# A change to a kernel

A Trainium2 kernel in Tile. Each change is traced through the code before it is run; then its result is given, and at the end why.

## The inputs

From the reference program:

~~~python
D_MODEL = 1024
BATCH = 1
SEQ = 256
DEPTH = 2
GRID_W = 64
CTX_LEN = 256
N_EVEN = (DEPTH + 1) // 2
N_ODD = DEPTH // 2
HEAD_DIM = 64
ATTN_HEADS = (D_MODEL // 2) // HEAD_DIM
ATTN_KV_HEADS = ATTN_HEADS // 4
ATTN_GROUP = ATTN_HEADS // ATTN_KV_HEADS
WINDOW = 128
ATTN_BLOCK = 128
ROPE_BASE = 10000.0
HGRN_EXPAND = 128
HGRN_WIDTH = D_MODEL // 2
HGRN_HEADS = HGRN_WIDTH // HGRN_EXPAND
HGRN_DK = HGRN_EXPAND
HGRN_DV = HGRN_EXPAND
CHUNK = 64
RET_HEADS = 4
RET_DK = D_MODEL // RET_HEADS
RET_DV = 2 * RET_DK
RET_BASE = 10000.0
FFN_HIDDEN = -(-8 * D_MODEL // (3 * 256)) * 256
A_Q = ATTN_HEADS * HEAD_DIM
A_KV = ATTN_KV_HEADS * HEAD_DIM
EVEN_PARTS = (('a_q', A_Q), ('a_k', A_KV), ('a_v', A_KV), ('b_q', HGRN_WIDTH), ('b_ff', HGRN_WIDTH),
              ('b_fb', HGRN_WIDTH), ('b_i', HGRN_WIDTH), ('b_g', HGRN_WIDTH))
EVEN_IN = A_Q + 2 * A_KV + 5 * HGRN_WIDTH
EVEN_OUT = A_Q + HGRN_HEADS * HGRN_DV
ODD_OUT = RET_HEADS * RET_DV
EPS = 1e-6
DN_HEADS = 8
def setup_inputs(seed=0):
    out = dict(first_inputs(seed))
    for name, value in second_inputs(seed + 1).items():
        if name != "x":
            out[name + "_2"] = value
    return out
def setup_inputs(seed=0):
    import zlib
    import numpy as np
    out = dict(_drawn_inputs(seed))
    spreads = {}
    factors = {'norm_g': 4.031,
     'attn_qk_norm_g': 8.0,
     'attn_sink': 8.0,
     'hgrn_out_norm_g': 8.0,
     'hgrn_lb': 8.0,
     'norm_mix_2': 4.818,
     'dn_norm_2': 7.643,
     'swa_q_norm_2': 8.0,
     'swa_k_norm_2': 8.0,
     'swa_sinks_2': 3.885,
     'norm_ffn_2': 3.041,
     'ffn_conv_b_2': 5.245}
    for name, (base, spread) in spreads.items():
        noise = np.random.default_rng([zlib.crc32(name.encode()), seed]).standard_normal(out[name].shape)
        drawn = base * np.exp(spread * noise) if base else spread * noise
        out[name] = jnp.asarray(drawn.astype(out[name].dtype))
    for name, factor in factors.items():
        out[name] = (out[name] * factor).astype(out[name].dtype)
    return out
~~~

## The kernel

This version passes the check below. Parts that the changes do not touch are left out, as marked.

~~~python
from contextlib import ExitStack, contextmanager
import numpy as np
import concourse.bass as bass
import concourse.tile as tile
from concourse import mybir
from concourse.ap import AP
from concourse._compat import with_exitstack
F32 = mybir.dt.float32
F32R = mybir.dt.float32r
I32 = mybir.dt.int32
AF = mybir.ActivationFunctionType
ALU = mybir.AluOpType
AX = mybir.AxisListType
PSUM = bass.MemoryType.PSUM
P = 128
D = 1024
NEG = -1.0e30
EPS = 1e-6
FFH = 2816
NFB = FFH // P
def _consts():
    c = {}
# ... lines 23 to 38 left out
    c["rmask"] = f(np.tile((np.arange(512) % 64 != 0)[None], (P, 1)))
# ... lines 40 to 43 left out
    for tb in range(2):
# ... lines 45 to 48 left out
    c["pinv"] = np.tile(pinv[None], (P, 1))
    groups = {"even": [k for k in c if k in ("rmask",) or k[:4] in ("acos", "asin")],
              "lev": [k for k in c if k.startswith("lev")]}
    groups["main"] = [k for k in c if not any(k in g for g in groups.values())]
    cols, arrs = {}, {}
    for g, names in groups.items():
        off = 0
        for k in names:
            cols[k] = (off, off + c[k].shape[1])
            off += c[k].shape[1]
        arrs[g] = np.ascontiguousarray(np.concatenate([c[k] for k in names], 1).astype(np.float32))
# ... lines 60 to 77 left out
_COLS, _ARRS = _consts()
def _rev(ap):
    dims = [list(d) for d in ap.ap]
    s, n = dims[-1]
    dims[-1] = [-s, n]
    return AP(ap.tensor, ap.offset + s * (n - 1), dims)
class Net:
    def __init__(self, ctx, tc, I, out):
        self.ctx, self.tc, self.nc, self.I, self.out = ctx, tc, tc.nc, I, out
        self.n = 0
        e = ctx.enter_context
        self.cp = e(tc.tile_pool(name="cp", bufs=1, reuse_waits="tile"))
        self.wp = e(tc.tile_pool(name="wp", bufs=2))
        self.st = e(tc.tile_pool(name="st", bufs=4))
        self.mpool = e(tc.tile_pool(name="mp", bufs=1, reuse_waits="tile"))
        self.gran, self.pool_every = 0, 4
    def t(self, pool, shape, dtype=F32, tag=None, bufs=None):
        self.n += 1
        kw = {} if bufs is None else {"bufs": bufs}
        return pool.tile(list(shape), dtype, tag=tag or f"u{self.n}", name=f"{tag or 'u'}_{self.n}", **kw)
    @contextmanager
    def psum(self, **banks):
        assert sum(banks.values()) == 8
        self.n += 1
        self.banks = banks
        with self.tc.tile_pool(name=f"ps{self.n}", bufs=1, space=PSUM, reuse_waits="tile") as self.ps:
            for tag in ("acc", "mod", "rc", "sm"):
                if tag in banks:
                    self.bank(tag)
            yield
    def bank(self, tag):
        if tag not in self.banks:
            tag = "acc" if tag == "mod" else "sm"
        return self.t(self.ps, [P, 512], tag=tag, bufs=self.banks[tag])
    def acc(self):
        return self.bank("acc")
    def sm(self):
        return self.bank("sm")
    def rc(self):
        return self.bank("rc")
    def sw(self):
        return self.bank("mod")
    def col(self, w=1, tag="col"):
        return self.t(self.st, [P, w], tag=f"{tag}{w}", bufs=8 if w == 1 else 3)
    def const(self, pool, group):
        a = _ARRS[group]
        ct = self.t(pool, a.shape, I32 if a.dtype == np.int32 else F32, tag=f"k_{group}", bufs=1)
        self.nc.sync.dma_start(ct, self.I[f"k_{group}"])
        return ct
    def c(self, name, group=None):
        a, b = _COLS[name]
        return (self.cmain if group is None else group)[:, a:b]
    def rsqrt(self, ss, w, scale):
        v = self.col(w, "rv")
        self.nc.gpsimd.tensor_scalar(v, ss, scale, EPS, ALU.mult, ALU.add)
        r = self.col(w, "rr")
        self.nc.gpsimd.tensor_tensor(r, v, self.neghalf[:, 0:w], ALU.pow)
        return r
    def split(self, hi, lo, src, lo_eng=None):
        self.nc.scalar.copy(hi, src)
        (lo_eng or self.nc.vector).tensor_tensor(lo, src, hi.bitcast(F32), ALU.subtract)
# ... lines 139 to 141 left out
        raw = v(self.t(self.wp, [P, 1024], tag="raw", bufs=4))
# ... lines 143 to 151 left out
    def mm3(self, out, ah, al, bh, bl, start, stop):
        mm = self.nc.tensor.matmul
        mm(out, lhsT=ah, rhs=bh, start=start, stop=False)
        mm(out, lhsT=ah, rhs=bl, start=False, stop=False)
        mm(out, lhsT=al, rhs=bh, start=False, stop=stop)
    def proj_tm(self, h, tbs, w, c0, cw, evac, rows=None, kbs=None, tail=0):
        kbs = list(range(w.shape[0] // P)) if kbs is None else list(kbs)
        per = min(len(kbs), 1024 // cw)
        outer = tail * per >= len(kbs)
        accs = {} if outer else {tb: self.acc() for tb in tbs}
        k0s = list(range(0, len(kbs), per))
        def load(k0):
            ks = kbs[k0:k0 + per]
            if rows is not None:
                srcs = rows(ks, c0, cw)
            else:
                s = w[ks[0] * P:(ks[-1] + 1) * P, c0:c0 + cw].rearrange("(k p) n -> p k n", p=P)
                srcs = [(0, P, 0, len(ks), s)]
            wh, wl = self.wload(srcs, len(ks), cw)
            return [(k, wh[:, j, :], wl[:, j, :]) for j, k in enumerate(ks)]
        def mul(tb, n, k, wh, wl):
            hh, hl = h(k)
            s = slice(n * P, n * P + P)
            self.mm3(accs[tb][:, :cw], hh[:, s], hl[:, s], wh, wl, k == kbs[0], k == kbs[-1])
        cut = len(k0s) - tail
        for k0 in k0s[:cut]:
            for kw in load(k0):
                for n, tb in enumerate(tbs):
                    mul(tb, n, *kw)
        last = [kw for k0 in k0s[cut:] for kw in load(k0)]
        for n, tb in enumerate(tbs):
            if outer:
                accs[tb] = self.acc()
            for kw in last:
                mul(tb, n, *kw)
            evac(tb, accs[tb][:, :cw])
    def proj_narrow(self, h, tbs, w, c0, cw, evac):
        for o in range(0, cw, 256):
            self.proj_tm(h, tbs, w, c0 + o, 256, lambda tb, pa, s=slice(o, o + 256): evac(tb, s, pa), tail=2)
    def wfm(self, w, c0):
        g = []
        for k0 in (0, 4):
            s = w[k0 * P:(k0 + 4) * P, c0:c0 + 256].rearrange("(k p) n -> p k n", p=P)
            g.append(self.wload([(0, P, 0, 4, s)], 4, 256))
        return lambda k: (g[k // 4][0][:, k % 4], g[k // 4][1][:, k % 4])
    def fm_block(self, h, t0, t1, wt, fb, out):
        s = slice(fb * P, fb * P + P)
        mm = self.nc.tensor.matmul
        for k in range(8):
            wh, wl = wt(k)
            hh, hl = h(k)
            mm(out, lhsT=wh[:, s], rhs=hh[:, t0:t1], start=k == 0, stop=False)
            mm(out, lhsT=wh[:, s], rhs=hl[:, t0:t1], start=False, stop=False)
            mm(out, lhsT=wl[:, s], rhs=hh[:, t0:t1], start=False, stop=k == 7)
    def fm_pair(self, h, T, w, c0):
        wt = self.wfm(w, c0)
        for f0 in range(0, 2, 512 // T):
            pa = self.acc().rearrange("p (f t) -> p f t", t=T)
            for f in range(512 // T):
                self.fm_block(h, 0, T, wt, f0 + f, pa[:, f])
            yield slice(f0, f0 + 512 // T), pa
    def setup(self):
        nc, I = self.nc, self.I
        self.cmain = self.const(self.cp, "main")
        self.ident = self.c("ident")
        self.neghalf = self.t(self.cp, [P, 40], tag="neghalf")
        nc.gpsimd.memset(self.neghalf, -0.5)
        self.half = self.t(self.cp, [P, 16], tag="half")
        nc.gpsimd.memset(self.half, 0.5)
        self.ones2 = self.t(self.cp, [P, 2], tag="ones2")
        nc.gpsimd.memset(self.ones2, 1.0)
        rows = self.t(self.wp, [P, 1024], tag="raw", bufs=4)[:96, :P]
        r8 = lambda a: a.rearrange("(k p) -> k p", p=P)
        self.vidx = {}
        at = 0
        def put(key, ap):
            nonlocal at
            n = ap.shape[0]
            nc.sync.dma_start(rows[at:at + n], ap)
            self.vidx[key] = at
            at += n
        put("c", I["c"].rearrange("o (k p) -> (o k) p", p=P))
        put("cc", r8(I["c_ctx"]))
        put("c2", I["c_2"].rearrange("o (k p) -> (o k) p", p=P))
        put("ng", I["norm_g"].rearrange("l s (k p) -> (l s k) p", p=P))
        put("nm", I["norm_mix_2"].rearrange("l (k p) -> (l k) p", p=P))
        put("nf", I["norm_ffn_2"].rearrange("l (k p) -> (l k) p", p=P))
        put("lb", I["hgrn_lb"].rearrange("l (k p) -> (l k) p", p=P))
        pt = self.sm()
        nc.tensor.transpose(pt[:, :at], rows[:at], self.ident[:at, :at])
        self.vc = self.t(self.cp, [P, 96], tag="vcols")
        nc.vector.tensor_copy(self.vc[:, :at], pt[:, :at])
        self.ones = self.t(self.cp, [P, 32], tag="ones")
        nc.gpsimd.memset(self.ones, 1.0)
        sil = self.sil = self.t(self.cp, [P, 24], tag="sil")
        nc.scalar.activation(sil, self.vc[:, 0:24], AF.Silu)
        self.cond = []
        for keys in ((0, 8), (16,)):
            s = self.t(self.cp, [P, 8, 32], tag=f"cond{len(self.cond)}")
            nc.gpsimd.memset(s, 0.0)
            for m, o in enumerate(keys):
                nc.vector.tensor_copy(s[:, :, m], sil[:, o:o + 8])
            self.cond.append(s)
    def vcol(self, key, i, n=8):
        a = self.vidx[key] + i * n
        return self.vc[:, a:a + n]
    def mods(self, w, bias, cond, nm):
        self.n += 1
        cols = self.t(self.mpool, [P, 2, 48], tag="modcols", bufs=4)
        dram = self.tc.dram_tile([nm, 6 * D], F32, name=f"moddram{self.n}")
        return {"w": w, "bias": bias, "cond": cond, "nm": nm, "cols": cols, "dram": dram}
    def mod_round(self, M, r, big=False):
        nc = self.nc
        w, cond = M["w"], M["cond"]
        pa = self.bank("mod")
        gw = 2 if big else 1
        for k in range(8):
            for g in range(0, 4, gw):
                raw = self.t(self.wp, [P, 1024], tag="raw", bufs=4) if big else self.t(self.mpool, [P, 512], tag="mraw", bufs=3)
                c0 = r * 2048 + g * 512
                nc.sync.dma_start(raw, w[k * P:k * P + P, c0:c0 + gw * 512])
                for q in range(gw):
                    nc.tensor.matmul(pa[32 * (g + q):32 * (g + q) + 32], lhsT=cond[:, k, :], rhs=raw[:, q * 512:q * 512 + 512],
                                     start=k == 0, stop=k == 7)
        self.mod_cols(M, r, pa, range(M["nm"]))
    def mod_sums(self, M, r, pool, v):
        nc = self.nc
        pa = self.bank("mod")
        for g in range(4):
            acc = self.t(pool, [P, 512], tag="macc", bufs=2)
            for k in range(8):
                raw = self.t(self.mpool, [P, 512], tag="mraw", bufs=3)
                c0 = r * 2048 + g * 512
                nc.sync.dma_start(raw, M["w"][k * P:k * P + P, c0:c0 + 512])
                if k:
                    nc.vector.scalar_tensor_tensor(acc, raw, v[:, k:k + 1], acc, ALU.mult, ALU.add)
                else:
                    nc.scalar.activation(acc, raw, AF.Copy, scale=v[:, 0:1])
            nc.tensor.matmul(pa[32 * g:32 * g + 32], lhsT=self.ones, rhs=acc, start=True, stop=True)
        self.mod_cols(M, r, pa, range(1))
    def mod_cols(self, M, r, pa, ms):
        nc = self.nc
        bias, cols, dram = M["bias"], M["cols"], M["dram"]
        row = self.t(self.mpool, [P, 512], tag="modrow", bufs=1)
        nc.gpsimd.memset(row, 0.0)
        for m in ms:
            src = bias[r * 2048:r * 2048 + 2048].rearrange("(g n) -> g n", n=512)
            nc.sync.dma_start(self.quads(row, m), src)
        nc.vector.tensor_tensor(row, pa, row, ALU.add)
        if r > 0:
            for m in ms:
                nc.sync.dma_start(dram[m, r * 2048:r * 2048 + 2048].rearrange("(g n) -> g n", n=512), self.quads(row, m))
        pt = self.bank("mod")
        for j in range(4):
            nc.tensor.transpose(pt[:, j * P:j * P + P], row[:, j * P:j * P + P], self.ident)
        v = pt.rearrange("p (j g q) -> p g j q", j=4, q=32)
        for m in ms:
            nc.vector.tensor_copy(cols[:, m, r * 16:r * 16 + 16].rearrange("p (g j) -> p g j", g=4), v[:, :, :, m])
    def quads(self, row, m):
        return row.rearrange("(g q) n -> g q n", q=32)[:, m]
    def modpair(self, cols, m, shift, scale, gain):
        a = self.t(self.mpool, [P, 8], tag="moda", bufs=4)
        self.nc.vector.scalar_tensor_tensor(a, cols[:, m, scale * 8:scale * 8 + 8], 1.0, gain, ALU.add, ALU.mult)
        return a, cols[:, m, shift * 8:shift * 8 + 8]
    def gate(self, pool, dram, m, sec, bufs=1):
        gt = self.t(pool, [P, D], tag="gate", bufs=bufs)
        self.nc.sync.dma_start(gt, dram[m, sec * D:sec * D + D].unsqueeze(0).to_broadcast([P, D]))
        return gt
    def square(self, x, pool, bufs=2):
        junk = self.t(pool, [P, x.shape[-1]], tag="xs", bufs=bufs)
        ss = self.col()
        self.nc.scalar.activation(junk, x, AF.Square, scale=float(D ** -0.5), accum_out=ss)
        return ss
    def norm_fm_rows(self, x, pool, bank="sm", part=EPS):
        nc = self.nc
        if isinstance(x, tuple):
            src, x = x[0], self.t(pool, [P, D], tag="xin", bufs=4)
            nc.sync.dma_start(x, src)
        ss = self.square(x if part is EPS else x[:, 512:], pool)
        rs = self.col(1, "rs")
        nc.gpsimd.tensor_scalar(ss, ss, part, None, ALU.add)
        nc.gpsimd.tensor_tensor(rs, ss, self.neghalf[:, 0:1], ALU.pow)
        diag = self.t(pool, [P, P], tag="diag", bufs=2)
        nc.vector.tensor_scalar(diag, self.ident, rs, None, ALU.mult)
        pts = []
        for half in range(2):
            pt = self.bank(bank)
            for j in range(4):
                k = half * 4 + j
                nc.tensor.matmul(pt[:, j * P:j * P + P], lhsT=x[:, k * P:k * P + P], rhs=diag, start=True, stop=True)
            pts.append(pt)
        return pts
    def norm_fm_cols(self, pts, ab, h, t0, pool):
        nc = self.nc
        a, b = ab
        hh, hl = h
        for half, pt in enumerate(pts):
            hf = self.t(pool, [P, 4, P], tag="hf", bufs=2)
            for j in range(4):
                k = half * 4 + j
                if j % 2:
                    nc.scalar.activation(hf[:, j], pt[:, j * P:j * P + P], AF.Identity, bias=b[:, k:k + 1], scale=a[:, k:k + 1])
                else:
                    nc.vector.tensor_scalar(hf[:, j], pt[:, j * P:j * P + P], a[:, k:k + 1], b[:, k:k + 1], ALU.mult, ALU.add)
# ... lines 356 to 359 left out
        def make(c0, last=False):
            def evac(tb, pa):
                w = pa.shape[-1]
                tmp = self.t(pool, [P, 512], tag="res", bufs=2)[:, :w]
                g = gt[tb // 2 * 2]
                nc.vector.tensor_tensor(tmp, pa, g[:, c0:c0 + w], ALU.mult)
                xc = x[tb][:, c0:c0 + w]
                (nc.vector if last and c0 else nc.gpsimd).tensor_tensor(xc, xc, tmp, ALU.add)
                if last:
                    (self.norm if c0 else self.norm_half)(tb)
            return evac
        return make
    def out_proj(self, h, tbs, w, x, gt, pool, rows=None, kbs=None):
        ev = self.residual(x, gt, pool)
        for c0 in (0, 512):
            self.proj_tm(h, tbs, w, c0, 512, ev(c0, True), rows=rows, kbs=kbs, tail=c0 // 128)
    def fm_tiles(self):
        hi, lo = self.hT
        return (hi, lo), lambda k: (hi[:, k], lo[:, k])
    def open_h(self, pool, T):
        self.T = T
        self.hT = tuple(self.t(pool, [P, 8, T], F32R, tag=nm) for nm in ("hTh", "hTl"))
    def scratch(self, x, ab):
        self.n += 1
        self.nx, self.nab, self.nss = x, ab(), {}
        self.ns = ExitStack()
        self.npool = self.ns.enter_context(self.tc.tile_pool(name=f"nm{self.n}", bufs=1, side="right", reuse_waits="tile"))
    def ffn(self, h, tbs, w_in, w_out, x, gt, follow, conv=None):
        nc, tc = self.nc, self.tc
        T = len(tbs) * P
        if follow:
            self.scratch(*follow)
        with tc.tile_pool(name=f"ff{self.n}", bufs=1, reuse_waits="tile") as pool:
            nb = 6 if T == 512 else 11
            gt = gt(pool)
            groups = [range(0, 6), range(6, 11)] if T == 512 else [range(0, 11)]
            for js in groups:
                hid = {}
                for j in js:
                    hi = self.t(pool, [P, 2, T], F32R, tag="hidh", bufs=nb)
                    lo = self.t(pool, [P, 2, T], F32R, tag="hidl", bufs=nb)
                    hid[j] = (hi, lo)
                    act = self.t(pool, [P, 2, T], tag="act", bufs=2)
                    c = (w_in, j * 256, FFH + j * 256)
                    for part, f, t, pa in self.first_pair(h, tbs, *c, pool, conv) if j == 0 else self.pairs(h, T, *c):
                        a = act[:, f, t]
                        if part == 1:
                            nc.vector.tensor_tensor(a, pa, a, ALU.mult)
                            self.split(hi[:, f, t], lo[:, f, t], a)
                        elif conv is None:
                            nc.scalar.activation(a, pa, AF.Silu)
                        else:
                            cv, cb = conv
                            for n, blk in enumerate(range(2 * j, 2 * j + 2)):
                                nc.vector.tensor_scalar(a[:, n], pa[:, n], cv[:, 2, blk:blk + 1], cb[:, blk:blk + 1], ALU.mult, ALU.add)
                                for s, tap in ((1, 1), (2, 0)):
                                    nc.vector.scalar_tensor_tensor(a[:, n, s:], pa[:, n, :T - s], cv[:, tap, blk:blk + 1], a[:, n, s:], ALU.mult, ALU.add)
                            nc.scalar.activation(a, a, AF.Silu)
                ev = self.residual(x, gt, pool)
                kbs = [2 * j + fb for j in js for fb in range(2)]
                for c0 in (0, 512):
                    end = js[-1] == 10
                    self.proj_tm(lambda k: (hid[k // 2][0][:, k % 2], hid[k // 2][1][:, k % 2]), tbs, w_out, c0, 512,
                                 ev(c0, end and follow is not None), kbs=kbs, tail=4 if end and c0 else 0)
    def pairs(self, h, T, w, *cols):
        for i, c0 in enumerate(cols):
            for fb, pa in self.fm_pair(h, T, w, c0):
                yield i, fb, slice(0, T), pa
    def first_pair(self, h, tbs, w, c0, c1, pool, together):
        nc = self.nc
        T = len(tbs) * P
        banks = [self.rc().rearrange("p (f t) -> p f t", t=T) for _ in range(2)] if together else None
        got = []
        def rows(ks, _, cw):
            return [(0, P, 0, len(ks), w[ks[0] * P:(ks[-1] + 1) * P, c:c + 256].rearrange("(k p) n -> p k n", p=P), slice(i * 256, i * 256 + 256))
                    for i, c in enumerate((c0, c1))]
        def evac(tb, pa):
            raw = self.t(pool, [P, 512], tag="res", bufs=2)
            nc.scalar.copy(raw, pa)
            t = slice(tb * P, tb * P + P)
            pt = None if together else self.sm().rearrange("p (i f t) -> p i f t", i=2, f=2)
            for i in range(2):
                for f in range(2):
                    nc.tensor.transpose(banks[i][:, f, t] if together else pt[:, i, f], raw[:, (2 * i + f) * P:(2 * i + f) * P + P], self.ident)
            got.append((t, pt))
        self.proj_tm(h, tbs, w, 0, 512, evac, rows=rows, tail=4)
        for t, pt in [(slice(0, T), banks)] if together else got:
            for i in range(2):
                yield i, slice(0, 2), t, pt[i] if together else pt[:, i]
    def bcast_rows(self, pool, ap, w, tag):
        r = self.t(pool, [P, w], tag=tag, bufs=1)
        self.nc.sync.dma_start(r, ap.unsqueeze(0).to_broadcast([P, w]))
        return r
    def softmax_rows(self, S, p, nmx, rs, scale, negsink):
        nc = self.nc
        nc.vector.tensor_reduce(nmx, S, AX.X, ALU.max, negate=True)
        nc.vector.tensor_scalar(nmx, nmx, scale, negsink, ALU.mult, ALU.min)
        nc.scalar.activation(p, S, AF.Exp, bias=nmx, scale=scale, accum_out=rs)
    def even(self, h, M, load, follow):
        nc, tc, I = self.nc, self.tc, self.I
        w = I["even_w_in"][0]
        TBS = [0, 1, 2, 3]
        AQ, AK, BQ, BFF, BFB, BI, BG = 0, 512, 768, 1280, 1792, 2304, 2816
        pool = lambda nm, **kw: tc.tile_pool(name=nm, bufs=1, reuse_waits="tile", **kw)
# ... lines 464 to 482 left out
            def gates_in(pair):
                for nm, c0 in (("ff", BFF), ("fb", BFB), ("q", BQ)):
                    st = src[nm, pair] = half(nm)
                    wt = self.wfm(w, c0 + pair * 256)
                    for fb in range(2):
                        pa = self.acc()
                        self.fm_block(h, 0, 512, wt, fb, pa)
                        nc.scalar.activation(st[fb], pa, AF.Copy, scale=0.5 if nm == "q" else 1.0)
# ... lines 491 to 497 left out
                    def ev_kv(tb, c, pa):
                        nc.scalar.copy(raw[tb][:, 512:], pa[:, :P])
                        nc.scalar.copy(av[:, tb], pa[:, P:])
# ... lines 501 to 532 left out
                def ev_g(tb, c, pa):
                    g = gs[tb][:, c]
                    nc.scalar.activation(g, pa, AF.Tanh, scale=0.5)
                    nc.vector.scalar_tensor_tensor(g, g, 1.0, pa, ALU.add, ALU.mult)
                    g2 = g.rearrange("p (h d) -> p h d", d=P)
                    nc.gpsimd.tensor_tensor(g2, g2, gain.unsqueeze(1).to_broadcast([P, 2, P]), ALU.mult)
# ... lines 539 to 551 left out
    def even_out(self, y, M, x, follow):
        nc, tc, I = self.nc, self.tc, self.I
        wo = I["even_w_out"][0]
        def rows(ks, c0, cw):
            r = []
            for i, k in enumerate(ks):
                if k < 4:
                    r.append((0, 64, i, i + 1, wo[k * 64:k * 64 + 64, c0:c0 + cw].unsqueeze(1)))
                    r.append((64, P, i, i + 1, wo[256 + k * 64:256 + k * 64 + 64, c0:c0 + cw].unsqueeze(1)))
                else:
                    r.append((0, P, i, i + 1, wo[k * P:k * P + P, c0:c0 + cw].unsqueeze(1)))
            return r
        self.scratch(x, follow)
        with tc.tile_pool(name="evo", bufs=1, reuse_waits="tile") as rp:
            gates = {2 * m: self.gate(rp, M["dram"], m, 2, 2) for m in range(2)}
            self.out_proj(y, [0, 1, 2, 3], wo, x, gates, rp, rows=rows)
    def hgrn_head(self, hp, ke, imask, hd, raw, lo2, hi2, v):
# ... lines 569 to 573 left out
        T = lambda: self.t(hp, [P, 512], tag="T", bufs=3)
        A = [self.t(hp, [P, 512], tag=f"A{d}{hd % 2}") for d in range(2)]
# ... lines 576 to 587 left out
        for d, kk in enumerate(sig):
            C = T() if d else C0
# ... lines 590 to 599 left out
            E = T()
# ... lines 601 to 615 left out
        for d in range(2):
            S = self.rc()
# ... lines 618 to 646 left out
        for n0 in (0, 4):
            U = [self.rc() for _ in range(2)]
# ... lines 649 to 667 left out
        for tb in range(4):
# ... lines 669 to 682 left out
        rs = self.rsqrt(ss, 4, 1.0 / P)
        nc.vector.tensor_tensor(tb3(sig[1]), tb3(o), rs.unsqueeze(2).to_broadcast([P, 4, P]), ALU.mult)
        yield
    def even_prep(self, ap, ke, raw, qT, kT):
        nc, I = self.nc, self.I
        gain = self.t(ap, [P, 10, 64], tag="qkg")
# ... lines 689 to 691 left out
        for tb in (2, 3, 0, 1):
# ... lines 693 to 730 left out
    def even_attention(self, ap, qT, kT, av, tbs):
        nc, tc, I = self.nc, self.tc, self.I
# ... lines 733 to 737 left out
        def scores(tb, g0, kv):
# ... lines 739 to 742 left out
            for g in range(2):
                S = self.sm()[:, :nk]
# ... lines 745 to 774 left out
        before = None
        for u in [(tb, g0, kv) for tb in tbs for g0 in (0, 2) for kv in range(2)]:
# ... lines 777 to 779 left out
            before = now
            yield
        output(*before)
    def load_x(self, pool, src, tag):
        r = []
        for tb in range(2):
            xt = self.t(pool, [P, D], tag=f"{tag}{tb}")
            self.nc.sync.dma_start(xt, src[tb * P:tb * P + P])
            r.append(xt)
        return r
    def norm_half(self, tb):
        if tb < len(self.nx):
            ss = self.square(self.nx[tb][:, :512], self.npool)
            self.nc.gpsimd.tensor_scalar(ss, ss, EPS, None, ALU.add)
            self.nss[tb] = ss
    def norm(self, tb):
        if tb < len(self.nx):
            pts = self.norm_fm_rows(self.nx[tb], self.npool, part=self.nss[tb])
            self.norm_fm_cols(pts, self.nab[tb // 2], self.hT, tb * P, self.npool)
    def normed(self):
        self.ns.close()
        return self.fm_tiles()[1]
    def layer_even(self, M, load):
        I = self.I
        TBS = [0, 1, 2, 3]
        cols = M["cols"]
        src = [I[nm][0, tb * P:tb * P + P] for nm in ("x", "ctx") for tb in range(2)]
        self.scratch([(a,) for a in src], lambda: None)
        pts = [self.norm_fm_rows(a, self.npool, banks) for a, banks in zip(self.nx, ("acc", "rc", "sm", "sm"))]
        self.mod_round(M, 0, big=True)
        ab = [self.modpair(cols, m, 0, 1, self.vcol("ng", 0)) for m in range(2)]
        for tb in TBS:
            self.norm_fm_cols(pts[tb], ab[tb // 2], self.hT, tb * P, self.npool)
        return lambda: self.even(self.normed(), M, load, lambda: [self.modpair(cols, m, 3, 4, self.vcol("ng", 1)) for m in range(2)])
    def even_ffn(self, x, M, M1, M2, M3, mp):
        I = self.I
        TBS = [0, 1, 2, 3]
        h = self.normed()
        self.mod_round(M1, 0)
        with self.tc.high_priority(-3000):
            for m, rs in ((M1, (1, 2)), (M2, (0, 1, 2)), (M3, (0, 1, 2))):
                for r in rs:
                    self.mod_sums(m, r, mp, self.sil[:, 0:8] if m is M1 else self.sil[:, 16:24])
        self.ffn(h, TBS, I["ffn_w_in"][0], I["ffn_w_out"][0], x, lambda p: {tb: self.gate(p, M["dram"], tb // 2, 5, 2) for tb in (0, 2)},
                 (x, lambda: [self.modpair(M1["cols"], m, 0, 1, self.vcol("ng", 2)) for m in range(2)]))
    def odd(self, h, x, M):
        nc, tc, I = self.nc, self.tc, self.I
        w, wo = I["odd_w_in"][0], I["odd_w_out"][0]
        TBS = [0, 1, 2, 3]
        with tc.tile_pool(name="od", bufs=1, reuse_waits="tile") as op:
            rope = self.const(op, "rope")
            co, si = rope[:, 0:256], rope[:, 256:512]
            for hp2 in range(2):
                yh = self.t(op, [P, 8, 256], F32R, tag="oyh", bufs=1)
                yl = self.t(op, [P, 8, 256], F32R, tag="oyl", bufs=1)
                for hd in (2 * hp2, 2 * hp2 + 1):
                    dec = self.t(op, [P, 4, 256], tag="dec", bufs=2)
                    nc.sync.dma_start(dec, I["k_dec"][:, hd * 1024:hd * 1024 + 1024].rearrange("p (s t) -> p s t", s=4))
                    v = self.t(op, [P, 4, 512], tag="ov", bufs=2)
                    self.proj_tm(h, TBS, w, 2048 + hd * 512, 512, lambda tb, pa: nc.scalar.copy(v[:, tb], pa), tail=0 if hd else 4)
                    fm = {}
                    for nm, c0, T in (("q", 0, 256), ("k", 1024, 512)):
                        wt = self.wfm(w, c0 + hd * 256)
                        tl = self.t(op, [P, 2, T], tag=f"o{nm}", bufs=2)
                        pas = []
                        for fb in range(2):
                            pa = self.acc()
                            self.fm_block(h, 0, T, wt, fb, pa[:, :T])
                            pas.append(pa)
                        if T == 512:
                            for fb in range(2):
# ... lines 851 to 866 left out
                    for s2 in range(2):
                        S = self.sm()
# ... lines 869 to 875 left out
                    for tb in range(2):
# ... lines 877 to 881 left out
                        nc.scalar.activation(y, o, AF.Square, accum_out=ss)
                        rs = self.rsqrt(ss, 1, 1.0 / 512)
                        nc.vector.scalar_tensor_tensor(y, o, rs, gs[:, tb], ALU.mult, ALU.mult)
                        py = self.sm()
                        for j in range(4):
# ... lines 887 to 889 left out
                if hp2 == 0:
                    gate = self.gate(op, M["dram"], 0, 2)
                else:
                    self.scratch(x[:2], lambda: [self.modpair(M["cols"], 0, 3, 4, self.vcol("ng", 3))])
                ev = self.residual(x, {0: gate}, op)
                for c0 in (0, 512):
                    self.proj_tm(lambda k, a=yh, b=yl: (a[:, k], b[:, k]), [0, 1], wo[hp2 * 1024:hp2 * 1024 + 1024], c0, 512, ev(c0, hp2 > 0),
                                 tail=hp2 * c0 // 128)
    def layer_odd(self, x, M, M1, done, room):
        I = self.I
        h = self.normed()
        done()
        self.odd(h, x, M)
        h = self.normed()
        self.setup2(room("c2"))
        self.open_h(room("h2"), 256)
        self.ffn(h, [0, 1], I["ffn_w_in"][1], I["ffn_w_out"][1], x, lambda p: {0: self.gate(p, M["dram"], 0, 5)},
                 (x[:2], lambda: [self.modpair(M1["cols"], 0, 0, 1, self.vcol("nm", 0))]))
    def setup2(self, cp):
        nc, I = self.nc, self.I
# ... lines 910 to 915 left out
        for i, nm in enumerate(("m_gt", "m_le")):
            nc.vector.tensor_copy(self.swmask[:, i * P:i * P + P], self.c(nm))
        with self.tc.tile_pool(name="s2", bufs=1, reuse_waits="tile") as sp:
# ... lines 919 to 961 left out
    def mixer2(self, h, x, M, l):
        nc, tc, I = self.nc, self.tc, self.I
        w = I["w_in_2"][l]
        TBS = [0, 1]
        Z, AB, SQ, SK, GA, GB = 3072, 4096, 4112, 5136, 5392, 6416
        pool = lambda name, **kw: tc.tile_pool(name=name, bufs=1, reuse_waits="tile", **kw)
        def gates(dst, c0):
            for hf in range(2):
                s = slice(hf * 512, hf * 512 + 512)
                self.proj_tm(h, TBS, w, c0 + hf * 512, 512, lambda tb, pa, s=s: nc.scalar.activation(dst[tb][:, s], pa, AF.Tanh, scale=0.5))
# ... lines 972 to 976 left out
                def ev_k(tb, pa):
                    nc.scalar.copy(sraw[tb][:, 1024:], pa[:, :256])
                    nc.vector.tensor_copy(dn.abr[:, tb], pa[:, 256:])
                def kab(ks, c0, cw):
                    r = lambda a, n: w[ks[0] * P:(ks[-1] + 1) * P, a:a + n].rearrange("(k p) n -> p k n", p=P)
                    return [(0, P, 0, len(ks), r(SK, 256), slice(0, 256)), (0, P, 0, len(ks), r(AB, 16), slice(256, 272))]
# ... lines 983 to 1017 left out
                def ev_z(tb, pa, hf=hf):
                    g = gz[tb][:, hf * 512:hf * 512 + 512].rearrange("p (h d) -> p h d", d=P)
                    pz = pa.rearrange("p (h d) -> p h d", d=P)
                    nc.scalar.activation(g, pz, AF.Tanh, scale=0.5)
                    nc.vector.scalar_tensor_tensor(g, g, 1.0, pz, ALU.add, ALU.mult)
                    nc.gpsimd.tensor_tensor(g, g, gain.unsqueeze(1).to_broadcast([P, 4, P]), ALU.mult)
# ... lines 1024 to 1039 left out
                        def ev_b(tb, pa, hf=hf):
                            c = yb[tb][:, hf * 512:hf * 512 + 512]
                            nc.vector.scalar_tensor_tensor(c, c, 1.0, pa, ALU.add, ALU.mult)
# ... lines 1043 to 1047 left out
                def ev_a(tb, pa, hf=hf):
                    c = yb[tb][:, hf * 512:hf * 512 + 512]
                    a = ga[tb][:, hf * 512:hf * 512 + 512]
                    nc.vector.scalar_tensor_tensor(a, a, 1.0, pa, ALU.add, ALU.mult)
                    nc.gpsimd.tensor_tensor(a, a, c, ALU.add)
                    pt = self.sm()
                    for j in range(4):
                        nc.tensor.transpose(pt[:, j * P:j * P + P], a[:, j * P:j * P + P], self.ident)
                    s = slice(tb * P, tb * P + P)
                    self.split(mh[:, hf * 4:hf * 4 + 4, s], ml[:, hf * 4:hf * 4 + 4, s], pt.rearrange("p (j t) -> p j t", t=P))
# ... lines 1058 to 1064 left out
        nc, I = self.nc, self.I
# ... lines 1066 to 1074 left out
        for tb in range(2):
# ... lines 1076 to 1106 left out
    def swa(self, ap, sraw, heads, out):
# ... lines 1108 to 1110 left out
        def queries(tb, kv):
            qh, ql = (self.t(ap, [P, 4, P], F32R, tag=nm, bufs=2) for nm in ("sqh", "sql"))
            pq = self.sm()
            for j in range(4):
                h0 = (kv * 8 + 2 * j) * 64
                nc.tensor.transpose(pq[:, j * P:j * P + P], sraw[tb][:, h0:h0 + P], self.ident)
            self.split(qh, ql, pq.rearrange("p (h t) -> p h t", t=P))
            return qh, ql
        def scores(tb, kv, gg, qh, ql):
# ... lines 1120 to 1125 left out
            for g0 in range(0, 4, per):
                S = self.sm()
                mask = (self.swmask[:, 256 - nk:] if tb else self.swmask[:, P:]).unsqueeze(1).to_broadcast([P, per, nk])
                nc.tensor.matmul(S, lhsT=self.identr, rhs=mask, start=True, stop=False)
                for j in range(per):
                    for i, (q, k) in enumerate(((qh, kTh), (qh, kTl), (ql, kTh))):
                        nc.tensor.matmul(S[:, j * nk:j * nk + nk], lhsT=q[r, g0 + j], rhs=k[r, kv, 0:nk],
                                         start=False, stop=j == per - 1 and i == 2)
# ... lines 1134 to 1138 left out
                for j in range(per):
                    g = g0 + j
                    nc.scalar.activation(Pm[:, g], S3[:, j], AF.Exp, bias=nmx[:, g:g + 1], scale=qso[:, g:g + 1], accum_out=rsum[:, g:g + 1])
            nc.vector.tensor_tensor(es, so, nmx, ALU.add)
            nc.scalar.activation(es, es, AF.Exp)
# ... lines 1144 to 1160 left out
        before = None
        for tb in range(2):
            for kv in range(2):
                q = queries(tb, kv)
                for gg in range(2):
# ... lines 1166 to 1168 left out
                    before = now
                    yield
        output(*before)
    def layer2(self, x, l, M, M1):
        I, cols = self.I, M["cols"]
        self.mixer2(self.normed(), x, M, l)
        h = self.normed()
        fcv = self.convs[l][1]
        self.ffn(h, [0, 1], I["w_up_2"][l], I["w_down_2"][l], x, lambda p: {0: self.gate(p, M["dram"], 0, 5)},
                 M1 and (x, lambda: [self.modpair(M1["cols"], 0, 0, 1, self.vcol("nm", l + 1))]), conv=(fcv[:, 0:3], fcv[:, 3]))
    def run(self):
        tc, nc, I = self.tc, self.nc, self.I
        with ExitStack() as right:
            pool = lambda st, name: st.enter_context(tc.tile_pool(name=name, bufs=1, side="right", reuse_waits="tile"))
            cx, h1 = ExitStack(), ExitStack()
            with self.psum(acc=2, sm=3, rc=2, mod=1):
                self.setup()
                M = [self.mods(I["mod_w"][l], I["mod_b"][l], self.cond[0], 2) for l in range(2)]
                M += [self.mods(I["w_ada_2"][l], I["b_ada_2"][l], self.cond[1], 1) for l in range(2)]
                self.open_h(h1.enter_context(tc.tile_pool(name="h1", bufs=1, reuse_waits="tile")), 512)
                even = self.layer_even(M[0], lambda: self.load_x(pool(right, "xp"), I["x"][0], "x") + self.load_x(pool(cx, "cx"), I["ctx"][0], "c"))
                even = even()
                x = next(even)
            with self.psum(acc=4, sm=3, mod=1), h1, cx:
                next(even, None)
                with tc.tile_pool(name="ma", bufs=1, reuse_waits="tile") as mp:
                    self.even_ffn(x, *M, mp)
                    self.layer_odd(x, M[1], M[2], cx.close, lambda nm: pool(right, nm))
            with self.psum(acc=3, sm=2, rc=2, mod=1):
                self.layer2(x[:2], 0, M[2], M[3])
                self.layer2(x[:2], 1, M[3], None)
                for tb in range(2):
                    nc.sync.dma_start(self.out[0, tb * P:tb * P + P], x[tb])
class Delta:
    def __init__(self, net, pool, h, w, l):
        self.net, self.nc, self.op, self.h, self.w, self.l = net, net.nc, pool, h, w, l
        net.n += 1
        self.ldram = net.tc.dram_tile([P, 1024], F32, name=f"ldram{net.n}")
        self.tdram = [net.tc.dram_tile([P, 256], F32, name=f"tdram{net.n}_{i}") for i in range(2)]
        self.cols8 = {nm: net.t(pool, [P, 2, 8], tag=f"d{nm}")
                      for nm in ("beta", "g", "gc", "neg", "k1", "kss", "ke", "tj", "sq", "kp", "qe")}
        self.gl = net.t(pool, [P, 8, 2, 2], tag="dgl")
        self.abr = net.t(pool, [P, 2, 16], tag="abr")
        self.kf, self.kT, self.wT, self.q = ([net.t(pool, [P, 4, P], tag=f"{nm}{pr}") for pr in range(4)] for nm in ("kf", "kT", "wT", "q"))
        self.W, self.LT, self.R = ([net.t(pool, [P, 4, 64], tag=f"{nm}{pr}") for pr in range(4)] for nm in ("W", "LT", "R"))
    def B(self, tag, bufs=2, pool=None):
        return self.net.t(pool or self.op, [P, 4, P], tag=tag, bufs=bufs)
    def pr8(self, nm, pr):
        return self.cols8[nm][:, :, 2 * pr:2 * pr + 2].rearrange("p t h -> p h t")
    @staticmethod
    def u3(a):
        return a.rearrange("p (u t) -> p u t", t=P)
    @staticmethod
    def uc(a):
        return a[:, :256].rearrange("p (u t) -> p u t", t=64)
    def chunks(self, out, l, r):
        for u in range(4):
            for c in range(2):
                s = slice(c * 64, c * 64 + 64)
                self.nc.tensor.matmul(out[s, u * 64:u * 64 + 64], lhsT=l(u, s), rhs=r(u, s), start=True, stop=True)
        return self.uc(out)
    @staticmethod
    def u4(a):
        return a.rearrange("p (h b) t -> p h b t", b=2)
    def wide(self, nm, pr, n=P):
        return self.pr8(nm, pr).unsqueeze(3).to_broadcast([P, 2, 2, n])
    def gates(self):
        net, nc, I, l = self.net, self.nc, self.net.I, self.l
# ... lines 1237 to 1239 left out
        wide = lambda v: v.unsqueeze(1).to_broadcast([P, 2, 8])
        nc.scalar.activation(beta, self.abr[:, :, 8:], AF.Tanh, scale=0.5)
        nc.vector.tensor_scalar(beta, beta, 0.5, 0.5, ALU.mult, ALU.add)
        nc.vector.tensor_tensor(a, self.abr[:, :, :8], wide(db), ALU.add)
        nc.scalar.activation(e, a, AF.Abs)
        nc.scalar.activation(e, e, AF.Exp, scale=-1.0)
# ... lines 1246 to 1252 left out
        for i, nm in enumerate(("tri", "blk")):
            for tb in range(2):
                nc.tensor.matmul(pg[:, i * 16 + tb * 8:i * 16 + tb * 8 + 8], lhsT=net.c(nm), rhs=g[:, tb], start=True, stop=True)
        for tb in range(2):
# ... lines 1257 to 1268 left out
        dcv, _ = net.convs[self.l]
        for _, pa in net.fm_pair(self.h, 256, self.w, c0 + pair * 256):
# ... lines 1271 to 1279 left out
    def row_sums(self, pr, G):
        for u in range(4):
            hd, tb = 2 * pr + u // 2, u % 2
            self.nc.tensor.matmul(G[:, u * P:u * P + P], lhsT=self.cols8["g"][:, tb, hd:hd + 1].to_broadcast([P, P]),
                                  rhs=self.net.c("tri"), start=True, stop=True)
        return self.u3(G)
    def keys(self, pr):
# ... lines 1287 to 1303 left out
        G = self.chunks(net.rc(), lambda u, s: self.cols8["g"][s, hd(u)[0], hd(u)[1]:hd(u)[1] + 1].to_broadcast([64, 64]), lambda u, s: net.c("trc")[s])
# ... lines 1305 to 1337 left out
    def levels(self, vp, prs):
        net, nc, u3, u4 = self.net, self.nc, self.u3, self.u4
        R, LT = self.R, self.LT
# ... lines 1341 to 1356 left out
        for pr in prs:
            F = self.full[pr % 2]
# ... lines 1359 to 1380 left out
    def values(self, pr):
        net, nc, u3, u4 = self.net, self.nc, self.u3, self.u4
        vf = self.B("tmp")
        self.conv_silu(2048, pr, vf, nc.vector)
        vp = net.sm()
        for u in range(4):
            nc.tensor.transpose(vp[:, u * P:u * P + P], vf[:, u], net.ident)
        nc.vector.tensor_tensor(u4(self.kf[pr]), u4(u3(vp)), self.wide("sq", pr), ALU.mult)
# ... lines 1389 to 1391 left out
        for tb in range(2):
# ... lines 1393 to 1435 left out
    def turn(self, ys):
        net, nc = self.net, self.nc
        hi, lo = ([net.t(self.op, [P, 2, 2, P], F32R, tag=f"{nm}{pr}") for pr in range(4)] for nm in ("kT", "q"))
        for tb, g, y in ys:
            py = net.sm()
            for i in range(4):
                nc.tensor.transpose(py[:, i * P:i * P + P], y[:, i], net.ident)
            for j in range(2):
                v = py[:, j * 256:j * 256 + 256].rearrange("p (h t) -> p h t", t=P)
                net.split(hi[2 * g + j][:, :, tb], lo[2 * g + j][:, :, tb], v)
        flat = lambda a, i: a[:, i].rearrange("p b t -> p (b t)")
        return lambda k: (flat(hi[k // 2], k % 2), flat(lo[k // 2], k % 2))
@with_exitstack
def tile_net(ctx: ExitStack, tc: tile.TileContext, ins, out: bass.AP):
    Net(ctx, tc, ins, out).run()
_INS = ["x", "c", "ctx", "c_ctx", "mod_w", "mod_b", "norm_g", "ffn_w_in", "ffn_w_out", "even_w_in", "even_w_out",
# ... lines 1452 to 1455 left out
def kernel(**inputs):
# ... lines 1457 to 1464 left out
    for key, a in arrays.items():
        ins[key[3:-5]] = nc.dram_tensor(key, a.shape, mybir.dt.from_np(a.dtype), kind="ExternalInput").ap()
    out = nc.dram_tensor("out_0_dram", (1, 256, D), F32, kind="ExternalOutput").ap()
# ... lines 1468 to 1472 left out
~~~

## The check

Each version is built for the chip and then run in the instruction-level simulator with its race detector on. The run must end, and the outputs must be finite and agree with the reference within bounds. A version can fail by a data race, a semaphore race, a deadlock, NaN or inf, wrong values, a read of memory that it has not written, or a refusal by the build. The simulator fills memory that was never written with NaN and refuses most reads of bytes that still belong to an earlier tile. Tile gives a tile its slot at its first write; tiles of one tag take their slots in the order in which the code first writes them, while other ready work may be reordered; a deadlock over slots is found when the kernel is built. The race detector takes semaphore waits and drains, with what follows from them, as order. Queue order serves between TensorE's matmuls and transposes, except in the row-tile case below; on another engine it does not order a compute instruction's write after an earlier compute instruction's read, whatever the distance. It also counts as data races, when nothing orders them, two engines on one PSUM bank and 32-partition quadrant, reads included; two matmuls from different row tiles of one tiling mode into one bank and quadrant; and two Pool instructions in which different Q7 cores both read or both write the same 16 partitions, the cores being counted from each operand's start partition. A wait on an engine's compute instruction covers its earlier compute instructions. Most reads of SBUF or PSUM bytes last written under another tensor's name are refused, padding included.

## Change 1, to the kernel above

~~~diff
--- before.py
+++ after.py
@@ -1,4 +1,5 @@
 from contextlib import ExitStack, contextmanager
+from itertools import chain
 import numpy as np
 import concourse.bass as bass
 import concourse.tile as tile
@@ -241,17 +242,20 @@
         nc.tensor.transpose(pt[:, :at], rows[:at], self.ident[:at, :at])
         self.vc = self.t(self.cp, [P, 96], tag="vcols")
         nc.vector.tensor_copy(self.vc[:, :at], pt[:, :at])
-        self.ones = self.t(self.cp, [P, 32], tag="ones")
-        nc.gpsimd.memset(self.ones, 1.0)
-        sil = self.sil = self.t(self.cp, [P, 24], tag="sil")
+        self.ones = self.t(self.cp, [P, 2, 32], tag="ones")
+        nc.gpsimd.memset(self.ones, 0.0)
+        for m in range(2):
+            nc.gpsimd.memset(self.ones[:, m, m:m + 1], 1.0)
+        sil = self.t(self.cp, [P, 24], tag="sil")
         nc.scalar.activation(sil, self.vc[:, 0:24], AF.Silu)
-        self.cond = []
+        self.cond, self.vs = [], []
         for keys in ((0, 8), (16,)):
             s = self.t(self.cp, [P, 8, 32], tag=f"cond{len(self.cond)}")
             nc.gpsimd.memset(s, 0.0)
             for m, o in enumerate(keys):
                 nc.vector.tensor_copy(s[:, :, m], sil[:, o:o + 8])
             self.cond.append(s)
+            self.vs.append([sil[:, o:o + 8] for o in keys])
     def vcol(self, key, i, n=8):
         a = self.vidx[key] + i * n
         return self.vc[:, a:a + n]
@@ -259,7 +263,7 @@
         self.n += 1
         cols = self.t(self.mpool, [P, 2, 48], tag="modcols", bufs=4)
         dram = self.tc.dram_tile([nm, 6 * D], F32, name=f"moddram{self.n}")
-        return {"w": w, "bias": bias, "cond": cond, "nm": nm, "cols": cols, "dram": dram}
+        return {"w": w, "bias": bias, "cond": self.cond[cond], "vs": self.vs[cond], "nm": nm, "cols": cols, "dram": dram}
     def mod_round(self, M, r, big=False):
         nc = self.nc
         w, cond = M["w"], M["cond"]
@@ -274,21 +278,29 @@
                     nc.tensor.matmul(pa[32 * (g + q):32 * (g + q) + 32], lhsT=cond[:, k, :], rhs=raw[:, q * 512:q * 512 + 512],
                                      start=k == 0, stop=k == 7)
         self.mod_cols(M, r, pa, range(M["nm"]))
-    def mod_sums(self, M, r, pool, v):
+    def mod_sums(self, M, r, pool):
         nc = self.nc
         pa = self.bank("mod")
+        vs = M["vs"][:M["nm"] if r == 0 else 1]
         for g in range(4):
-            acc = self.t(pool, [P, 512], tag="macc", bufs=2)
+            accs = [self.t(pool, [P, 512], tag=f"macc{m}", bufs=2 - m) for m in range(len(vs))]
             for k in range(8):
                 raw = self.t(self.mpool, [P, 512], tag="mraw", bufs=3)
                 c0 = r * 2048 + g * 512
                 nc.sync.dma_start(raw, M["w"][k * P:k * P + P, c0:c0 + 512])
-                if k:
-                    nc.vector.scalar_tensor_tensor(acc, raw, v[:, k:k + 1], acc, ALU.mult, ALU.add)
-                else:
-                    nc.scalar.activation(acc, raw, AF.Copy, scale=v[:, 0:1])
-            nc.tensor.matmul(pa[32 * g:32 * g + 32], lhsT=self.ones, rhs=acc, start=True, stop=True)
-        self.mod_cols(M, r, pa, range(1))
+                for v, acc in zip(vs, accs):
+                    if k:
+                        nc.vector.scalar_tensor_tensor(acc, raw, v[:, k:k + 1], acc, ALU.mult, ALU.add)
+                    else:
+                        nc.scalar.activation(acc, raw, AF.Copy, scale=v[:, 0:1])
+            for m, acc in enumerate(accs):
+                nc.tensor.matmul(pa[32 * g:32 * g + 32], lhsT=self.ones[:, m], rhs=acc, start=m == 0, stop=m == len(accs) - 1)
+            if g == 3:
+                self.mod_cols(M, r, pa, range(len(vs)))
+            yield
+    def fill(self, n):
+        for _ in range(n):
+            next(self.todo, None)
     def mod_cols(self, M, r, pa, ms):
         nc = self.nc
         bias, cols, dram = M["bias"], M["cols"], M["dram"]
@@ -399,6 +411,7 @@
                     hi = self.t(pool, [P, 2, T], F32R, tag="hidh", bufs=nb)
                     lo = self.t(pool, [P, 2, T], F32R, tag="hidl", bufs=nb)
                     hid[j] = (hi, lo)
+                    self.fill(2 if T == 512 else 1)
                     act = self.t(pool, [P, 2, T], tag="act", bufs=2)
                     c = (w_in, j * 256, FFH + j * 256)
                     for part, f, t, pa in self.first_pair(h, tbs, *c, pool, conv) if j == 0 else self.pairs(h, T, *c):
@@ -815,11 +828,7 @@
         I = self.I
         TBS = [0, 1, 2, 3]
         h = self.normed()
-        self.mod_round(M1, 0)
-        with self.tc.high_priority(-3000):
-            for m, rs in ((M1, (1, 2)), (M2, (0, 1, 2)), (M3, (0, 1, 2))):
-                for r in rs:
-                    self.mod_sums(m, r, mp, self.sil[:, 0:8] if m is M1 else self.sil[:, 16:24])
+        self.todo = chain.from_iterable(self.mod_sums(m, r, mp) for m, rs in ((M1, (0, 1, 2)), (M2, (0, 1, 2)), (M3, (0, 1, 2))) for r in rs)
         self.ffn(h, TBS, I["ffn_w_in"][0], I["ffn_w_out"][0], x, lambda p: {tb: self.gate(p, M["dram"], tb // 2, 5, 2) for tb in (0, 2)},
                  (x, lambda: [self.modpair(M1["cols"], m, 0, 1, self.vcol("ng", 2)) for m in range(2)]))
     def odd(self, h, x, M):
@@ -837,6 +846,7 @@
                     nc.sync.dma_start(dec, I["k_dec"][:, hd * 1024:hd * 1024 + 1024].rearrange("p (s t) -> p s t", s=4))
                     v = self.t(op, [P, 4, 512], tag="ov", bufs=2)
                     self.proj_tm(h, TBS, w, 2048 + hd * 512, 512, lambda tb, pa: nc.scalar.copy(v[:, tb], pa), tail=0 if hd else 4)
+                    self.fill(1)
                     fm = {}
                     for nm, c0, T in (("q", 0, 256), ("k", 1024, 512)):
                         wt = self.wfm(w, c0 + hd * 256)
@@ -1183,8 +1193,8 @@
             cx, h1 = ExitStack(), ExitStack()
             with self.psum(acc=2, sm=3, rc=2, mod=1):
                 self.setup()
-                M = [self.mods(I["mod_w"][l], I["mod_b"][l], self.cond[0], 2) for l in range(2)]
-                M += [self.mods(I["w_ada_2"][l], I["b_ada_2"][l], self.cond[1], 1) for l in range(2)]
+                M = [self.mods(I["mod_w"][l], I["mod_b"][l], 0, 2) for l in range(2)]
+                M += [self.mods(I["w_ada_2"][l], I["b_ada_2"][l], 1, 1) for l in range(2)]
                 self.open_h(h1.enter_context(tc.tile_pool(name="h1", bufs=1, reuse_waits="tile")), 512)
                 even = self.layer_even(M[0], lambda: self.load_x(pool(right, "xp"), I["x"][0], "x") + self.load_x(pool(cx, "cx"), I["ctx"][0], "c"))
                 even = even()
~~~

### Trace

1. The hunks, in order.
 - An import of `chain`.
 - `setup`: tile `ones` (pool cp) goes from [P, 32] of 1.0 to [P, 2, 32], zero except `ones[:, m, m]`. `self.sil` becomes local, and `self.vs` holds slices of it.
 - `mods`: `cond` becomes an index, and the dict gains `vs`.
 - `mod_sums`: becomes a generator with one or two accumulators, tags `macc0` (bufs 2) and `macc1` (bufs 1). It issues one or two matmuls per 32-partition quadrant of the `mod` bank, calls `mod_cols` at g == 3, and yields after each g. `fill(n)` advances `self.todo`.
 - `ffn`: `self.fill(2 or 1)` inside the loop over j, after the hid tiles.
 - `even_ffn`: the eager `mod_round(M1, 0)` and the eager sums go, and a lazy chain over M1, M2, M3 replaces them.
 - `odd`: `self.fill(1)` per head.
 - `run`: passes 0 and 1 instead of cond tiles.

2. `ones`. The zero memset and the two one-column memsets run on GpSimd over all 128 partitions, so each core rewrites its own 16 partitions. The bytes overlap as write after write in one tile, and Tile tracks that. `lhsT=self.ones[:, m]` is [128, 32] with unit step. Output row q of the quadrant is the sum of ones[:, m, q] times acc, so only row m is non-zero. This operand is legal for TensorE.

3. Accumulation in PSUM. With two accumulators, m=0 has start=True, stop=False and m=1 has start=False, stop=True. Is any bit of another quadrant cleared? The Trainium skill's PSUM page says that on trn2 the clearing matmul affects the bank only in the quadrants that it writes. At g=0 that is partitions 0 to 31, at g=3 it is 96 to 127. Row 0 receives sum0 + 0, row 1 receives 0 + sum1. That closes by the page together with `start=m == 0`. Each matmul uses all 128 contraction rows, so different row tiles do not arise.

4. Shape of `vs`. `M["vs"][:M["nm"] if r == 0 else 1]` parses with the conditional as the upper bound. M1 r=0 gives two slices, `sil[:, 0:8]` and `sil[:, 8:16]`. M1 r=1, 2 gives one. M2 and M3 give `sil[:, 16:24]`. `mod_cols` then gets range(2) or range(1), and `quads(row, m)` picks partitions 32g + m, the rows just computed. The values agree with what `mod_round` produced for both conditions.

5. `macc` slots. For M1 r=0 each g writes macc0 and macc1 by a ScalarE copy, then seven VectorE updates each, then the matmuls. macc1 has one slot: g=1's first write waits for g=0's matmul m=1. That matmul needs only accumulators already traced. No cycle appears here. Growth is 2 KiB for macc1 and 128 bytes for ones. The full space total cannot be formed from the printed lines.

6. Trip counts. Each `next` runs one g. Three sources with three rounds of four g give 36. The even FFN has 11 values of j with 2 each: 22. `odd` has four heads: 26. The odd FFN gives 1 per j, so the thirty-sixth falls at j=9. Everything ends inside the `psum(acc=4, sm=3, mod=1)` block and inside pool `ma`. Later fills in layer2 get the default None.

7. The bank across yields. `pa = self.bank("mod")` stays live from g=0 to g=3 while other code is traced. Does that code take `mod`? In `ffn` the banks are acc, and sm in `first_pair`; a missing rc falls to sm. The printed lines of `odd` use acc and sm; lines 851 to 866 are left out and are not guessed at. `mod_cols` takes its second `mod` tile after the read `tensor_tensor(row, pa, row, ALU.add)`, which frees pa. In the printed code this closes.

8. Consumers of later rounds. M1 rounds 1 and 2 finish at next 12, in the even FFN at j=5, ahead of `odd`'s gate and of `modpair(M["cols"], 0, 3, 4, ...)`. M2 r=0 finishes at next 16, before the odd FFN's follow. M2's rounds end at 24, in `odd`. M3 r=0 ends at 28, and layer2 reads it later. These are in order.

9. Consumer of M1 round 0. The even FFN is called with follow `(x, lambda: [self.modpair(M1["cols"], m, 0, 1, self.vcol("ng", 2)) for m in range(2)])`. Is the lambda evaluated late, at the first norm, or early? `ffn` opens with `if follow: self.scratch(*follow)`, and `scratch` runs `self.nx, self.nab, self.nss = x, ab(), {}`. The parentheses call it there, before the pool `ff` opens and before the loop over j.

10. What those calls read. `modpair` issues `scalar_tensor_tensor(a, cols[:, m, 8:16], 1.0, gain, ...)` for m = 0 and 1, on M[1]'s `cols`. The writer of columns 0 to 15 is `mod_cols(M1, 0, ...)`. It formerly ran from `self.mod_round(M1, 0)`, which is removed. Now it runs at the fourth `next`, which is the second `next` of the fill at j=1. Is there any earlier writer? `mods` only makes the tile. `layer_even` runs `mod_round(M, 0, big=True)` for M[0] only. The even code's left-out lines receive M[0] as their M, not M[1]. `self.todo` does not exist before `even_ffn`, and assigning the chain advances nothing. So no printed line writes M[1]'s cols before the read.

11. Could Tile move the write before the read? Dependencies follow traced order: the later `tensor_copy` into the same cols is a write after the read, so it waits for the read. The read is therefore of bytes that no instruction has written under this tile. The slot is also only given at the first write, which comes later in the code. The shift half, `cols[:, m, 0:8]`, is only returned as a view and is read at the norm, after j=10, so that half is fine. The scale half `a` is not.

12. Forecast. The fault is certain on every schedule: VectorE reads M1's modcols 8 to 15 before round 0 has been summed. NaN would follow in the next norm, but the unwritten read itself is met first. A builder that objects to a tile read without a slot is the lesser alternative. The forecast is a read of memory that was never written.

Verdict before the run: it reads memory that it has not written, or goes out of bounds (chance of passing: 3 in 100).

### Result

The version read memory that it had not written, or went out of bounds.

~~~text
RuntimeError: Attempt to read data for sbuf tensor modcols_20_111 (id: 17) accessed memory that's uninitialized
~~~

## Trying a fix

Steps 9 and 10 found it: counting `self.n` from `psum` through `setup`, `modcols_20` is M[1]'s `cols`; 111 and id 17 add no location. Pairs must be built after `fill` has run round 0. Deferring `ab()` to `norm` does so without summing that round eagerly.

~~~diff
--- before.py
+++ after.py
@@ -394,5 +394,5 @@
     def scratch(self, x, ab):
         self.n += 1
-        self.nx, self.nab, self.nss = x, ab(), {}
+        self.nx, self.nab, self.nss = x, ab, {}
         self.ns = ExitStack()
         self.npool = self.ns.enter_context(self.tc.tile_pool(name=f"nm{self.n}", bufs=1, side="right", reuse_waits="tile"))
@@ -809,4 +809,6 @@
         if tb < len(self.nx):
             pts = self.norm_fm_rows(self.nx[tb], self.npool, part=self.nss[tb])
+            if callable(self.nab):
+                self.nab = self.nab()
             self.norm_fm_cols(pts, self.nab[tb // 2], self.hT, tb * P, self.npool)
     def normed(self):
~~~

The pairs are now traced at the first `norm`, after 22 advances; M[1]'s round 0 needs four. Later follows also find their rounds finished, at 16 and 28 advances. Each call still takes at most two of four `moda` slots, and no bytes or banks are added. The remaining risk is a left-out use of `self.nab`, or a race hidden behind the first stop; a pass is likely. Chance of passing: 84 in 100.

The patched version passed the check.

The run confirms that the fault is cured, and no second one showed; the patched version was not run on a chip. The order is real: `modpair` is traced after the sums it reads, with all 36 kept in the chain. Given up is the early building of the pairs, now left to the first `norm` at every `scratch` whose norms follow. In the printed lines no other read of these columns is traced ahead of the sums that write them.

## Why change 1 failed

The deciding rule is the check's: most reads of bytes never written are refused, this VectorE read among them. Before the change, `self.mod_round(M1, 0)` stood ahead of `self.ffn` in `even_ffn`, so a pair built at once by `ab()` already found its columns written. That line's place in the code was the protection.

A chip would be harmed too (not run): the scale `a` would be computed from leftover SBUF bytes, and nothing recomputes it before the norm uses it.

The trace in hindsight. Steps 9 and 10 decided it and hold. So do the counts of steps 6 and 8: 36 group sums, 22 of them in the even FFN and 26 after `odd`. Step 11 correctly kept Tile from moving the write ahead. The result settles the doubt in step 12: the build let the read through and the simulator stopped it. Step 7 left open whether the omitted lines of `odd` take the `mod` bank, and step 5 could not form the space total. The patched version keeps the chain and its fills as they were and passes, so neither point was a fault.

To carry over. When an eager computation becomes a generator advanced inside a later loop, find every read of its results and check where each lambda that wraps such a read is really called, counting the `next` that first writes those bytes.
